# A change to a kernel

A Trainium2 kernel in raw Bass. Each change is traced through the code before it is run; then its result is given, and at the end why.

## The inputs

From the reference program:

~~~python
D_MODEL = 1024
BATCH = 1
SEQ = 256
DEPTH = 2
N_MIXERS = 2
N_CONV_LAYERS = (DEPTH + 1) // 2
N_SSD_LAYERS = DEPTH // 2
RMS_EPS = 1e-6
FFN_RESIDUAL_WEIGHT = 0.5
D_FF = 2816
SC_WIDTH = 3
SSD_EXPAND = 2
D_INNER = SSD_EXPAND * D_MODEL
SSD_HEAD_DIM = 64
SSD_HEADS = D_INNER // SSD_HEAD_DIM
SSD_GROUPS = 8
SSD_HPG = SSD_HEADS // SSD_GROUPS
D_STATE = 128
SSD_CONV_WIDTH = 4
SSD_CONV_DIM = D_INNER + 2 * SSD_GROUPS * D_STATE
SSD_IN_DIM = D_INNER + SSD_CONV_DIM + SSD_HEADS
SSD_CHUNK = 128
N_MEM = 256
XA_HEADS = 4
XA_HEAD_DIM = D_MODEL // XA_HEADS
kernel_name = "hybrid_shortconv_ssd_macaron_memxattn"
~~~

The reference program's inputs, by name, type and shape:

~~~text
x: float32 [1, 256, 1024]
mem: float32 [1, 256, 1024]
ffn_norm: float32 [2, 2, 1024]
ffn_w_gate_up: float32 [2, 2, 1024, 5632]
ffn_w_down: float32 [2, 2, 2816, 1024]
mix_norm: float32 [2, 1024]
conv_w_in: float32 [1, 1024, 3072]
conv_kernel: float32 [1, 3, 1024]
conv_w_out: float32 [1, 1024, 1024]
ssd_w_in: float32 [1, 1024, 6176]
ssd_conv_kernel: float32 [1, 4, 4096]
ssd_conv_bias: float32 [1, 4096]
ssd_dt_bias: float32 [1, 32]
ssd_a_log: float32 [1, 32]
ssd_d_skip: float32 [1, 32]
ssd_gate_norm: float32 [1, 2048]
ssd_w_out: float32 [1, 2048, 1024]
xa_norm: float32 [2, 1024]
xa_mem_norm: float32 [2, 1024]
xa_w_q: float32 [2, 1024, 1024]
xa_w_kv: float32 [2, 1024, 2048]
xa_w_o: float32 [2, 1024, 1024]
final_norm: float32 [1024]
~~~

## The kernel

This version passes the check below. Parts that the changes do not touch are left out, as marked.

~~~python
from contextlib import ExitStack
import numpy as np
import concourse.bass as bass
from concourse import mybir
F32 = mybir.dt.float32
F32R = mybir.dt.float32r
ALU = mybir.AluOpType
ACT = mybir.ActivationFunctionType
AX = mybir.AxisListType
P = 128
SEQ = 256
D_MODEL = 1024
# ... lines 13 to 18 left out
GROUPS = 8
HPG = 4
HD = 64
SSD_HEADS = GROUPS * HPG
CHUNK = 128
# ... lines 24 to 28 left out
UNIT_W = KT * P
DOWN_W = FT // 2 * P
SLOTS = 4
# ... lines 32 to 40 left out
C_DSKIP = C_ALOG + SSD_HEADS
C_EYE = C_DSKIP + SSD_HEADS
C_TRI = C_EYE + P
C_MASK = C_TRI + P
C_ALL = C_MASK + P
NORM_MIX0, NORM_XA0, NORM_MIX1, NORM_XA1, NORM_FINAL, NORM_MEM = 1, 2, 5, 6, 8, 9
PHASES = [
    ("gu0", 44, UNIT_W), ("down0", 16, DOWN_W), ("conv_in", 24, UNIT_W), ("conv_out", 8, UNIT_W),
    ("q0", 8, UNIT_W), ("k0", 8, UNIT_W), ("v0", 8, UNIT_W), ("o0", 8, UNIT_W),
    ("gu1", 44, UNIT_W), ("down1", 16, DOWN_W), ("gu2", 44, UNIT_W), ("down2", 16, DOWN_W),
    ("z", 16, UNIT_W), ("xbc", 32, UNIT_W), ("ssd_out", 16, UNIT_W),
    ("q1", 8, UNIT_W), ("k1", 8, UNIT_W), ("v1", 8, UNIT_W), ("o1", 8, UNIT_W),
    ("gu3", 44, UNIT_W), ("down3", 16, DOWN_W),
]
LAST_NORM = 8
def plan():
    first, uses, n, used = {}, {}, 0, [0] * 4
    for name, units, _ in PHASES:
        first[name], uses[name] = n, list(used)
# ... lines 60 to 64 left out
    return first, uses, n
def trunk(nc, x_t, mem_t, small, w_gu, w_down, w_conv_in, w_conv_out, w_z, w_xbc, w_dt, w_ssd_out,
          w_q, w_k, w_v, w_o, out_t):
    first, uses, n_units = plan()
# ... lines 69 to 71 left out
    with ExitStack() as ctx:
# ... lines 73 to 77 left out
        def f32_at(name, cols, offset):
            return nc.alloc_sbuf_tensor_at(name, [P, cols], F32, offset=offset)[:, :]
        def sem(name):
            return ctx.enter_context(nc.semaphore(name))
        x = sb("x", [P, KT, SEQ])
        h_hi, h_lo = sb("h_hi", [P, KT, SEQ], F32R), sb("h_lo", [P, KT, SEQ], F32R)
        (a_hi, a_hi_at), (a_lo, a_lo_at) = (sb_at(n, [P, FT, SEQ], F32R) for n in ("a_hi", "a_lo"))
        raw = sb("raw", [P, SLOTS, DOWN_W])
        w_hi, w_hi_at = zip(*(sb_at(f"w_hi{s}", [P, DOWN_W], F32R) for s in range(SLOTS)))
        w_lo, w_lo_at = zip(*(sb_at(f"w_lo{s}", [P, DOWN_W], F32R) for s in range(SLOTS)))
# ... lines 88 to 93 left out
        decay = nc.alloc_sbuf_tensor_at("decay", [P, GROUPS, 2, HPG * CHUNK], F32, offset=mark + (-mark) % 32)
# ... lines 95 to 103 left out
        m = over("m", [P, 2 * HPG * CHUNK])
        wdt = over("wdt", [P, KT, SSD_HEADS])
        assert at[0] <= nc.sbuf_base
        cst = sb("cst", [P, C_ALL])
        ones = sb("ones", [P, P])
        eye_r, mask_r = (sb(n, [P, P], F32R) for n in ("eye_r", "mask_r"))
        ssq, sq = sb("ssq", [P, SEQ]), sb("sq", [P, SEQ])
        root, var, rms, rms_k, rms_mem = sb("root", [P, SEQ]), sb("var", [P, SEQ]), sb("rms", [P, SEQ]), sb("rms_k", [P, SEQ]), sb("rms_mem", [P, SEQ])
        t1_all, t2_all, gate_all = (sb(n, [P, 2, SEQ]) for n in ("t1", "t2", "gate"))
        t1, t2, gate = ([t[:, i] for i in range(2)] for t in (t1_all, t2_all, gate_all))
        padded = sb("padded", [P, 4 + SEQ])
        acc = [sb(f"acc{i}", [P, SEQ]) for i in range(2)]
        pt_hi, pt_lo = a_hi[:, 16:18, :], a_lo[:, 16:18, :]
        tile = 4 * SEQ
        m = [m[:, :], f32_at("m1", 2 * HPG * CHUNK, a_hi_at + 16 * tile)]
        c_t = [f32_at(f"c_t{i}", SEQ, at_) for i, at_ in enumerate((a_hi_at + 20 * tile, a_hi_at + 21 * tile, a_lo_at + 20 * tile))]
# ... lines 120 to 125 stand in the diff
        normed = [t[:, i] for t in (t1_all, t2_all, gate_all, xd) for i in range(2)]
        first_squares = [t[:, i] for t in (t1_all, t2_all) for i in range(2)]
        y_off, xs = t1
        y = [t2_all, sb("y1", [P, 2, GW])]
        sq_y, zs = sq, gate_all
        var_y, rms_y = sb("var_y", [P, 2]), sb("rms_y", [P, 2])
        rms_n, var_n, root_n, sum_y, root_y = (sb(n, [P, 2]) for n in ("rms_n", "var_n", "root_n", "sum_y", "root_y"))
        H = SSD_HEADS
        d = {n: sb("dt_" + n, [P, 2, H]) for n in ("sp", "nacum")}
        for i, n in enumerate(("x", "abs", "e", "u", "ln", "c", "inv", "da")):
            c0 = UNIT_W + SEQ + i % 2 * 2 * H
            d[n] = raw[:, i // 2, c0:c0 + 2 * H].rearrange("p (c h) -> p c h", c=2)
        a_exp, e_acum, dsd, rest = (sb(n, [P, H]) for n in ("a_exp", "e_acum", "dsd", "rest"))
        tri = cst[:, C_TRI:C_TRI + P]
        bank = [ctx.enter_context(nc.psum_tensor(f"bank{i}", [P, 512], F32)) for i in range(8)]
        mem_in, gain_in, cst_in, dt_in = sem("mem_in"), sem("gain_in"), sem("cst_in"), sem("dt_in")
        x_in = [sem(f"x_in{c}") for c in range(KT // 2)]
        square_ready = sem("square_ready")
        landed = [sem(f"landed{s}") for s in range(SLOTS)]
        hi_ready, lo_ready = sem("hi_ready"), sem("lo_ready")
        unit_done = sem("unit_done")
        evac = [sem(f"evac{b}") for b in range(4)]
        silu_ready = sem("silu_ready")
        ahi_ready, a_ready = sem("ahi_ready"), sem("a_ready")
        x_ready = sem("x_ready")
        hhi_ready, h_ready = sem("hhi_ready"), sem("h_ready")
        ssq_step, ss_done = sem("ssq_step"), sem("ss_done")
        consts = sem("consts")
        var_ready, root_ready = sem("var_ready"), sem("root_ready")
        small_var_ready, small_root_ready = sem("small_var_ready"), sem("small_root_ready")
        ones_set, pads_set = sem("ones_set"), sem("pads_set")
        dve_step, act_step, pool_step = sem("dve_step"), sem("act_step"), sem("pool_step")
        mem_val, mem_hi, mem_lo = sem("mem_val"), sem("mem_hi"), sem("mem_lo")
        kv_hi = sem("kv_hi")
        s_done, max_ready, exp_ready, probs_ready = sem("s_done"), sem("max_ready"), sem("exp_ready"), sem("probs_ready")
        pt_done, pthi_ready, pt_ready = sem("pt_done"), sem("pthi_ready"), sem("pt_ready")
        o_done, ohi_ready, o_ready = sem("o_done"), sem("ohi_ready"), sem("o_ready")
# ... lines 163 to 169 stand in the diff
        state_done, st_ready = sem("state_done"), sem("st_ready")
        yoff_ready, ysum_ready, rmsy_ready = sem("yoff_ready"), sem("ysum_ready"), sem("rmsy_ready")
        y_done, yo_done, zs_ready, y_ready, ysq_ready, yn_ready = (
            sem(n) for n in ("y_done", "yo_done", "zs_ready", "y_ready", "ysq_ready", "yn_ready"))
        yt_done, yhi_ready, yt_ready = sem("yt_done"), sem("yhi_ready"), sem("yt_ready")
        out_ready, out_landed = sem("out_ready"), sem("out_landed")
        def at_least(eng, s, value):
            if isinstance(value, int) and value <= 0:
                return
# ... lines 179 to 184 stand in the diff
            return t % banks, uses[phase][t % banks] + t // banks
        FFN_A = {0: 0, 1: FT + KT + KT, 2: 2 * FT + 2 * KT, 3: 3 * FT + 3 * KT}
        CONV_A, Q_A = FT, {0: FT + KT, 1: 3 * FT + 2 * KT}
        X_COUNT = {"down0": 0, "conv_out": KT, "down1": 2 * KT, "down2": 3 * KT, "down3": 4 * KT}
        OUT_NORM = {"down0": 1, "conv_out": 2, "o0": 3, "down1": 4, "down2": 5, "ssd_out": 6, "o1": 7, "down3": 8}
        SS_INDEX = {0: 0, "mem": 1, 1: 2, 2: 3, 3: 4, 4: 5, 5: 6, 6: 7, 7: 8, 8: 9}
        def ssq_count(b):
# ... lines 192 to 201 left out
        SSD_STEPS = 4 * (GROUPS + 3) + 2
        SSD_UNITS = 4 * GROUPS + KT
        block = ctx.enter_context(nc.Block())
        @block.sync
        def _(sp):
            sp.dma_start(cst[:, 0:C_CONVK], small[:, 0:C_CONVK]).then_inc(gain_in, 16)
            def load(n, src, i=0):
                at_least(sp, lo_ready, n - SLOTS + 1 + SLOTS * i)
                sp.dma_start(raw[:, n % SLOTS, 0:width[n]], src).then_inc(landed[n % SLOTS], 16)
            def load_x(c):
                sp.dma_start(x[:, 2 * c:2 * c + 2, :], x_t[:, 2 * c:2 * c + 2, :]).then_inc(x_in[c], 16)
            def load_phase(name, w, units):
                n0 = first[name]
# ... lines 215 to 221 left out
                if name == "gu0":
                    sp.dma_start(cst[:, C_CONVK:C_ALL], small[:, C_CONVK:C_ALL]).then_inc(cst_in, 16)
                    sp.dma_start(mem[:, :, :], mem_t).then_inc(mem_in, 16)
# ... lines 225 to 227 left out
                else:
                    with sp.Fori(1, units // SLOTS) as i:
# ... lines 230 to 232 left out
            whole = {"conv_in": w_conv_in, "conv_out": w_conv_out, "z": w_z, "xbc": w_xbc, "ssd_out": w_ssd_out}
            for name, units, _ in PHASES:
# ... lines 235 to 238 left out
                if name == "ssd_out":
                    sp.dma_start(mem[:, :, :], mem_t).then_inc(mem_in, 16)
                if name == "down1":
                    sp.dma_start(wdt[:, :, :], w_dt).then_inc(dt_in, 16)
            for k in range(KT):
                sp.wait_ge(out_ready, k + 1)
                sp.dma_start(out_t[:, k, :], a_out(k)).then_inc(out_landed, 16)
            sp.wait_ge(out_landed, 16 * KT)
        @block.scalar
        def _(act):
            def copy(out, in_, scale=1.0):
                return nc.scalar.activation(out, in_, ACT.Copy, scale=scale)
            def split(n, i=0):
# ... lines 252 to 255 left out
                at_least(act, unit_done, n - SLOTS + 1 + SLOTS * i)
                copy(w_hi[s][:, 0:width[n]], raw[:, s, 0:width[n]]).then_inc(hi_ready, 1)
# ... lines 258 to 260 left out
            def new_h(b, k):
                copy(h_hi[:, k, :], x[:, k, :], gain(b, k)).then_inc(hhi_ready, 1)
            def a_part(j, count, src, signal, i=None):
                act.wait_ge(*signal)
                copy(a_hi[:, j, :], src).then_inc(ahi_ready, 1)
            def ffn_unit(f, n, s, i, j_of, opening=False):
# ... lines 267 to 276 left out
                else:
                    copy(j_of(a_hi), t2[q][:, :]).then_inc(ahi_ready, 1)
# ... lines 279 to 299 left out
            def conv():
                n0 = first["conv_in"]
                for t in range(3 * KT):
# ... lines 303 to 305 left out
                    if t % 3 == 2:
                        b, use = bank_use("conv_in", t)
                        act.wait_ge(evac[b], use + 1)
                        copy(a_hi[:, t // 3, :], t2[t // 3 % 2][:, :]).then_inc(ahi_ready, 1)
                project_out("conv_out", 1)
            def attention(layer):
                n0 = first[f"q{layer}"]
                for s in range(24):
# ... lines 314 to 316 left out
                    for h in range(HEADS):
                        if s == 11 + 2 * h:
                            act.wait_ge(max_ready, HEADS * layer + h + 1)
                            for tt in range(2):
                                nc.scalar.activation(probs[h][:, tt, :], bank[5][:, tt * 256:tt * 256 + 256], ACT.Exp,
                                                     bias=neg_mx[:, tt:tt + 1], accum_out=tot[:, tt:tt + 1]).then_inc(exp_ready, 1)
                        if s == 19 + 2 * h:
                            o_part(layer, h)
                    if s < KT:
                        act.wait_ge(mem_val, KT * layer + s + 1)
                        copy(mn_hi[:, s, :], gate[s % 2][:, :]).then_inc(mem_hi, 1)
                        b, use = bank_use(f"q{layer}", s)
                        act.wait_ge(evac[b], use + 1)
                        copy(a_hi[:, KT + s, :], t2[s % 2][:, :]).then_inc(ahi_ready, 1)
                    elif s < 2 * KT:
                        act.wait_ge(unit_done, n0 + s + 1)
                        copy(k_hi[:, s - KT, :], bank[s % 4][:, 0:N_MEM]).then_inc(kv_hi, 1)
                    elif s % 2:
                        act.wait_ge(unit_done, n0 + s + 1)
                        c = (s - 2 * KT) // 2
                        for mt in range(2):
                            copy(v_hi[:, mt, c * 256:c * 256 + 256], bank[2 * (c % 2) + mt][:, 0:256]).then_inc(kv_hi, 1)
# ... lines 339 to 343 left out
            def pt_part(layer, h):
                act.wait_ge(pt_done, HEADS * layer + h + 1)
                at_least(act, o_done, HEADS * layer + h)
                copy(pt_hi[:, :, :], bank[6][:, 0:512].rearrange("p (a n) -> p a n", a=2)).then_inc(pthi_ready, 1)
            def o_part(layer, h):
                act.wait_ge(o_done, HEADS * layer + h + 1)
                copy(a_hi[:, 2 * h:2 * h + 2, :], bank[7][:, 0:512].rearrange("p (a n) -> p a n", a=2)).then_inc(ohi_ready, 1)
            def decays(l):
                g, c = l // 2, l % 2
                act.wait_ge(l_done, l + 1)
                for r in range(HPG):
                    hd = g * HPG + r
                    ins = nc.scalar.activation(decay[:, g, c, r * P:r * P + P], bank[5 + l % 2][:, r * P:r * P + P],
                                               ACT.Exp, bias=d["nacum"][:, c, hd:hd + 1])
                ins.then_inc(decay_ready, 1)
            def ssd():
                nz = first["z"]
                lcount = 0
                for s in range(16):
# ... lines 363 to 367 left out
                    if s == 1:
                        act.wait_ge(dt_x, 1)
                        nc.scalar.activation(d["e"][:, :, :], d["abs"][:, :, :], ACT.Exp, scale=-1.0).then_inc(dt_e, 1)
                        nc.scalar.activation(a_exp[:, :], cst[:, C_ALOG:C_ALOG + H], ACT.Exp).then_inc(dt_e, 1)
                        act.wait_ge(dt_u, 1)
                        nc.scalar.activation(d["ln"][:, :, :], d["u"][:, :, :], ACT.Ln).then_inc(dt_ln, 1)
                    if s % 2:
                        act.wait_ge(unit_done, nz + s + 1)
                        g = s // 2
                        for tt in range(2):
                            b = 2 * (g % 2) + tt
                            copy(z[:, tt, g * GW:g * GW + GW], bank[b][:, 0:GW], rms_n[:, tt:tt + 1]).then_inc(evac[b], 1)
                    if s == 2:
                        act.wait_ge(acum_ready, 2)
                        nc.scalar.activation(e_acum[:, :], d["nacum"][:, 1, :], ACT.Exp, scale=-1.0).then_inc(acum_exp, 1)
                        nc.scalar.activation(dsd[:, :], rest[:, :], ACT.Exp).then_inc(acum_exp, 1)
# ... lines 384 to 388 left out
                for k in range(KT):
                    act.wait_ge(normed_ready, k + 1)
                    copy(h_hi[:, k, :], normed[k]).then_inc(hhi_ready, 1)
                nx = first["xbc"]
                for t in range(SSD_STEPS):
                    G, q = divmod(t, 4)
                    if t < SSD_UNITS:
                        split(nx + t + AHEAD)
                    g = G - 4
                    if 0 <= g < GROUPS and q == 1:
                        act.wait_ge(yt_done, g + 1)
                        for u in range(2):
                            j = 2 * g + u
                            copy(a_hi[:, j, :], bank[5][:, u * SEQ:u * SEQ + SEQ], col(C_GATE, j)).then_inc(yhi_ready, 1)
                    if G < GROUPS:
                        act.wait_ge(unit_done, nx + t + 1)
                        at_least(act, xbc_ready, t - 1)
                        nc.scalar.activation(acc[t % 2][:, :], bank[q][:, 0:SEQ], ACT.Identity, bias=col(C_SSDB, t),
                                             scale=col(C_SSDK, 4 * t + 3)).then_inc(conv_begun, 1)
                    if 0 < t <= 4 * GROUPS:
                        silu_xbc(*divmod(t - 1, 4))
                    g = G - 2
                    if 0 <= g < GROUPS and q == 2:
                        act.wait_ge(state_done, g + 1)
                        at_least(act, yo_done, g)
                        copy(state, bank[4][:, 0:GW]).then_inc(st_ready, 1)
                    g = G - 1
                    if 0 <= g < GROUPS:
                        if q == 1:
                            act.wait_ge(cb_done, 2 * g + 2)
                            at_least(act, state_done, g - 1)
                            copy(b_nat[g % 2], bank[6][:, 256:384]).then_inc(bn_ready, 1)
                        if q == 2:
                            act.wait_ge(xt_done, g + 1)
                            at_least(act, y_done, g)
                            at_least(act, xs_ready, g)
                            copy(xn[:, :, :], bank[5][:, :].rearrange("p (a n) -> p a n", a=2)).then_inc(xn_ready, 1)
                            at_least(act, y_added, g)
                            for r in range(HPG):
# ... lines 428 to 433 stand in the diff
                            at_least(act, y_ready, g)
                            nc.scalar.activation(zs[:, :, :], z[:, :, g * GW:g * GW + GW], ACT.Silu).then_inc(zs_ready, 1)
                    g = G - 3
                    if 0 <= g < GROUPS and q == 1:
                        act.wait_ge(y_ready, g + 1)
                        for c in range(2):
                            if g or c:
# ... lines 441 to 447 left out
            def silu_xbc(G, q):
                b, use = bank_use("xbc", q)
                act.wait_ge(evac[b], use + G + 1)
                if q == 0:
                    at_least(act, cb_done, 2 * G)
                elif q == 1:
                    at_least(act, yo_done, G - 2)
                else:
                    at_least(act, xt_done, G)
                out = c_t[G % 3] if q == 1 else act_xbc[q]
# ... lines 458 to 471 left out
            copy(eye_r[:, :], cst[:, C_EYE:C_EYE + P]).then_inc(consts, 1)
            copy(mask_r[:, :], cst[:, C_MASK:C_MASK + P]).then_inc(consts, 1)
# ... lines 474 to 483 left out
        def _(dve):
            chain = [0]
            def step(ins):
                chain[0] += 1
                ins.then_inc(dve_step, 1)
                dve.wait_ge(dve_step, chain[0])
            def tt(out, a, b, op=ALU.mult):
                return nc.vector.tensor_tensor(out, a, b, op)
            def stt(out, a, scalar, b, op0=ALU.mult, op1=ALU.mult):
                return nc.vector.scalar_tensor_tensor(out=out, in0=a, scalar=scalar, in1=b, op0=op0, op1=op1)
            def rest_of(lo, value, hi):
                return tt(lo, value, hi.bitcast(F32), ALU.subtract)
# ... lines 496 to 501 left out
            def new_h(b, k):
                dve.wait_ge(hhi_ready, H_FIRST[b] + k + 1)
                stt(h_lo[:, k, :], x[:, k, :], gain(b, k), h_hi[:, k, :].bitcast(F32), op1=ALU.subtract).then_inc(h_ready, 1)
            def norm(b, out=None):
                dve.wait_ge(ss_done, SS_INDEX[b] + 1)
                out = (rms if out is None else out)[:, :]
                nc.vector.tensor_scalar(var[:, :], bank[4][:, 0:SEQ], 1.0 / D_MODEL, EPS, ALU.mult, ALU.add).then_inc(var_ready, 1)
                dve.wait_ge(root_ready, SS_INDEX[b] + 1)
                inverse_root(out, var[:, :], root[:, :])
            def inverse_root(out, v, root_v):
                step(nc.vector.reciprocal(out, root_v))
                step(tt(root_v, v, out))
                step(tt(root_v, root_v, out))
# ... lines 515 to 518 left out
            def ffn_unit(f, n, s, i, j, opening=False):
# ... lines 520 to 526 left out
                if not up:
                    at_least(dve, silu_ready, FT * f + j - 1)
                    tt(t1[q][:, :], bank[b][:, 0:SEQ], rms[:, :]).then_inc(evac[b], 1)
                else:
                    dve.wait_ge(silu_ready, FT * f + j + 1)
                    at_least(dve, a_ready, FFN_A[f] + j - 1)
                    tt(t2[q][:, :], bank[b][:, 0:SEQ], gate[q][:, :]).then_inc(evac[b], 1)
# ... lines 534 to 546 left out
            def project_out(phase, per_tile, banks, with_scale):
                n0 = first[phase]
                for k in range(KT):
# ... lines 550 to 553 left out
                    if with_scale:
                        tt(acc[k % 2][:, :], bank[b][:, 0:SEQ], rms_k[:, :]).then_inc(evac[b], 1)
                        dve.wait_ge(evac[b], use + 1)
                        tt(x[:, k, :], x[:, k, :], acc[k % 2][:, :], ALU.add).then_inc(x_ready, 1)
                    else:
                        tt(x[:, k, :], bank[b][:, 0:SEQ], x[:, k, :], ALU.add).then_inc(evac[b], 1)
# ... lines 560 to 565 left out
            def conv():
                n0 = first["conv_in"]
                for t in range(3 * KT):
# ... lines 569 to 575 left out
                    if q == 0:
                        tt(t1[0][:, :], bank[b][:, 0:SEQ], rms_k[:, :]).then_inc(evac[b], 1)
# ... lines 578 to 580 left out
                    elif q == 1:
                        tt(padded[:, 2:2 + SEQ], bank[b][:, 0:SEQ], t1[0][:, :]).then_inc(evac[b], 1)
                        split(n0 + t + AHEAD)
                        dve.wait_ge(evac[b], use + 1)
                        step(nc.vector.tensor_scalar(acc[0][:, :], padded[:, 0:SEQ], col(C_CONVK, 3 * j), None, ALU.mult))
                        for w in range(1, 3):
                            step(stt(acc[0][:, :], padded[:, w:w + SEQ], col(C_CONVK, 3 * j + w), acc[0][:, :], op1=ALU.add))
                    else:
                        at_least(dve, a_ready, CONV_A + j - 1)
                        tt(t2[j % 2][:, :], bank[b][:, 0:SEQ], acc[0][:, :]).then_inc(evac[b], 1)
# ... lines 591 to 593 left out
            def softmax_max(layer, h):
# ... lines 595 to 598 left out
                nc.vector.tensor_scalar(neg_mx[:, :], mx[:, :], -1.0, None, ALU.mult).then_inc(max_ready, 1)
            def softmax_norm(layer, h):
                dve.wait_ge(exp_ready, 2 * (HEADS * layer + h) + 2)
                step(nc.vector.reciprocal(inv_tot[:, :], tot[:, :]))
                for t in range(2):
                    nc.vector.tensor_scalar(probs[h][:, t, :], probs[h][:, t, :], inv_tot[:, t:t + 1], None,
                                            ALU.mult).then_inc(probs_ready, 1)
# ... lines 606 to 612 left out
            def attention(layer):
                n0 = first[f"q{layer}"]
                for s in range(24):
# ... lines 616 to 624 left out
                    if s < KT:
# ... lines 626 to 629 left out
                        stt(gate[s % 2][:, :], mem[:, s, :], gain(NORM_MEM + layer, s), rms_mem[:, :]).then_inc(mem_val, 1)
                        dve.wait_ge(unit_done, n0 + s + 1)
                        b, use = bank_use(f"q{layer}", s)
                        at_least(dve, a_ready, Q_A[layer] + s - 1)
                        tt(t2[s % 2][:, :], bank[b][:, 0:SEQ], rms_k[:, :]).then_inc(evac[b], 1)
# ... lines 635 to 650 left out
                            cols = slice(c * 256, c * 256 + 256)
                            rest_of(v_lo[:, mt, cols], bank[b][:, 0:256], v_hi[:, mt, cols]).then_inc(evac[b], 1)
                        if s > 16:
                            pt_part(layer, (s - 17) // 2)
                        split(n0 + s + AHEAD)
                    for h in range(HEADS):
                        if s == 11 + 2 * h:
# ... lines 658 to 665 stand in the diff
                    step(stt(d["x"][:, c, :], bank[7][:, c * H:c * H + H], rms_n[:, c:c + 1],
                             cst[:, C_DTB:C_DTB + H], op1=ALU.add))
                stt(d["abs"][:, :, :], d["x"][:, :, :], -1.0, d["x"][:, :, :], op1=ALU.max).then_inc(dt_x, 1)
                dve.wait_ge(dt_e, 2)
                nc.vector.tensor_scalar(d["u"][:, :, :], d["e"][:, :, :], 1.0, None, ALU.add).then_inc(dt_u, 1)
                dve.wait_ge(dt_u, 1)
                step(stt(d["c"][:, :, :], d["u"][:, :, :], -1.0, d["e"][:, :, :], op0=ALU.add, op1=ALU.subtract))
                step(nc.vector.reciprocal(d["inv"][:, :, :], d["u"][:, :, :]))
                step(tt(d["c"][:, :, :], d["c"][:, :, :], d["inv"][:, :, :]))
                dve.wait_ge(dt_ln, 1)
                step(tt(d["c"][:, :, :], d["ln"][:, :, :], d["c"][:, :, :], ALU.subtract))
                step(stt(d["sp"][:, :, :], d["x"][:, :, :], 0.0, d["c"][:, :, :], op0=ALU.max, op1=ALU.add))
                for c in range(2):
                    ins = stt(d["da"][:, c, :], d["sp"][:, c, :], -1.0, a_exp[:, :])
                ins.then_inc(da_ready, 1)
            def acum_chain():
                dve.wait_ge(acum_done, 1)
                nc.vector.tensor_scalar(d["nacum"][:, :, :], bank[7][:, 64:64 + 2 * H].rearrange("p (c h) -> p c h", c=2),
                                        -1.0, None, ALU.mult).then_inc(acum_ready, 1)
                dve.wait_ge(acum_ready, 1)
                tt(rest[:, :], bank[7][:, 128:128 + H], d["nacum"][:, 0, :], ALU.add).then_inc(acum_ready, 1)
            def ssd():
                nz = first["z"]
                for s in range(16):
                    split(nz + s + AHEAD)
                    if s == 0:
                        norm(NORM_MIX1)
                        nc.vector.tensor_scalar(var_n[:, :], bank[4][:, 256:260].rearrange("p (a b) -> p a b", a=2)[:, :, 0],
                                                1.0 / D_MODEL, EPS, ALU.mult, ALU.add).then_inc(small_var_ready, 1)
# ... lines 695 to 700 left out
                    if s == 3:
                        dve.wait_ge(acum_exp, 2)
                        tt(dsd[:, :], dsd[:, :], d["sp"][:, 0, :]).then_inc(dsd_ready, 1)
                        dve.wait_ge(dsd_ready, 1)
                    if s >= 4 and s < 12:
                        k = s - 4
                        stt(normed[k], x[:, k, :], gain(NORM_MIX1, k), rms[:, :]).then_inc(normed_ready, 1)
# ... lines 708 to 711 left out
                nx = first["xbc"]
                for t in range(SSD_STEPS):
                    G, q = divmod(t, 4)
                    g = G - 4
                    if 0 <= g < GROUPS and q == 1:
                        dve.wait_ge(yhi_ready, 2 * g + 2)
                        for u in range(2):
# ... lines 719 to 724 stand in the diff
                        dve.wait_ge(conv_begun, t + 1)
                        o = acc[t % 2]
                        for w in range(3):
                            late = 3 - w
                            ins = stt(o[:, late:SEQ], bank[q][:, 0:SEQ - late], col(C_SSDK, 4 * t + w), o[:, late:SEQ], op1=ALU.add)
                            if w < 2:
# ... lines 731 to 742 stand in the diff
                    if 0 <= g < GROUPS and q == 2:
                        dve.wait_ge(xd_ready, g + 1)
                        at_least(dve, yt_done, g - 1)
                        dve.wait_ge(y_done, g + 1)
                        tt(y[g % 2][:, :, :], bank[7][:, :].rearrange("p (a n) -> p a n", a=2), xd[:, :, :], ALU.add).then_inc(y_added, 1)
                    g = G - 1
                    if 0 <= g < GROUPS:
                        if q == 1:
# ... lines 751 to 774 stand in the diff
                    tt(x[:, k, :], bank[b][:, k // 4 * SEQ:k // 4 * SEQ + SEQ], x[:, k, :], ALU.add).then_inc(evac[b], 1)
                    split(nx + SSD_UNITS + k + AHEAD)
                    new_h(OUT_NORM["ssd_out"], k)
            nc.vector.memset(ones[:, :], 1.0).then_inc(ones_set, 1)
            step(nc.vector.memset(padded[:, 0:4], 0.0))
            dve.wait_ge(gain_in, 16)
            for k in range(KT):
                if k == 2:
# ... lines 783 to 799 left out
            for k in range(KT):
                stt(a_out(k), x[:, k, :], gain(NORM_FINAL, k), rms[:, :]).then_inc(out_ready, 1)
        @block.gpsimd
        def _(pool):
            steps = [0]
            chain = [0]
            def square_sum(src, k):
                if k == 0:
                    nc.gpsimd.tensor_tensor(ssq[:, :], src, src, ALU.mult).then_inc(ssq_step, 1)
                    steps[0] += 1
                    return
                nc.gpsimd.tensor_tensor(sq[:, :], src, src, ALU.mult).then_inc(ssq_step, 1)
# ... lines 812 to 841 left out
            def inverse_root_y():
                def step(ins, done=pool_step):
                    ins.then_inc(done, 1)
                    if done is pool_step:
                        chain[0] += 1
                        pool.wait_ge(pool_step, chain[0])
                r, v, w = rms_y[:, :], var_y[:, :], root_y[:, :]
                step(nc.gpsimd.tensor_scalar(v, sum_y[:, :], 1.0 / GW, EPS, ALU.mult, ALU.add))
                step(nc.gpsimd.tensor_scalar(r.bitcast(mybir.dt.int32), v.bitcast(mybir.dt.int32), -0.5, float(0x5f3759df), ALU.mult, ALU.add))
                for i in range(3):
                    step(nc.gpsimd.tensor_tensor(w, v, r, ALU.mult))
                    step(nc.gpsimd.tensor_tensor(w, w, r, ALU.mult))
# ... lines 854 to 861 stand in the diff
                        at_least(pool, yn_ready, 2 * g)
                        inverse_root_y()
                    g = G - 3
                    if 0 <= g < GROUPS and q == 0:
                        pool.wait_ge(yoff_ready, g + 1)
                        pool.wait_ge(y_added, g + 1)
                        nc.gpsimd.tensor_tensor(y[g % 2][:, 1, :], y[g % 2][:, 1, :], y_off, ALU.add).then_inc(ysum_ready, 1)
                        pool.wait_ge(ysum_ready, g + 1)
                        pool.wait_ge(zs_ready, g + 1)
                        nc.gpsimd.tensor_tensor(y[g % 2][:, :, :], y[g % 2][:, :, :], zs[:, :, :], ALU.mult).then_inc(y_ready, 1)
# ... lines 872 to 892 left out
        def _(pe):
            def mm(out, lhs, rhs, start, stop, check=False):
                return nc.tensor.matmul(out, lhs, rhs, start=start, stop=stop, skip_group_check=check)
            def three(out, lh, ll, rh, rl, start, stop, check=False):
                mm(out, lh, rh, start, False, check)
                mm(out, lh, rl, False, False, check)
                return mm(out, ll, rh, False, stop, check)
            def half(out, k):
                return out[:, k // 4 * SEQ:k // 4 * SEQ + SEQ]
            def unit(n, out, blocks, k0, r_hi, r_lo, start, stop, i=0, ready=None, check=False):
                s = n % SLOTS
                pe.wait_ge(lo_ready, n + 1 + SLOTS * i)
                for k in range(blocks):
# ... lines 906 to 908 left out
                    ins = three(out[:, 0:SEQ], w_hi[s][:, w], w_lo[s][:, w], r_hi[:, k0 + k, :], r_lo[:, k0 + k, :],
                                start and k == 0, stop and k == blocks - 1, check)
                ins.then_inc(unit_done, 1)
            def norm(b):
                pe.wait_ge(ssq_step, ssq_count(b))
                at_least(pe, var_ready, SS_INDEX[b])
                ins = mm(bank[4][:, 0:SEQ], ones[:, :], ssq[:, :], True, True)
                if b == NORM_MIX1:
                    for t in range(2):
                        ins = mm(bank[4][:, 256 + 2 * t:258 + 2 * t], ssq[:, t * P:t * P + P], ones[:, 0:2], True, True)
                ins.then_inc(ss_done, 1)
            def free(phase, t, banks=4, i=0):
                b, use = bank_use(phase, t, banks)
                at_least(pe, evac[b], use + i)
                return bank[b]
            def ffn(f):
                b = {0: 0, 1: 3, 2: 4, 3: 7}[f]
                n0, name = first[f"gu{f}"], f"gu{f}"
# ... lines 927 to 934 left out
                n0 = first[name]
# ... lines 936 to 1019 left out
            def output_tile(layer, t, k0, k1):
                n = first[f"o{layer}"] + t
# ... lines 1022 to 1024 left out
                for k in range(k0, k1):
# ... lines 1026 to 1028 left out
                    ins = three(bank[t % 4][:, 0:SEQ], w_hi[n % SLOTS][:, w], w_lo[n % SLOTS][:, w], a_hi[:, k, :], a_lo[:, k, :],
# ... lines 1030 to 1036 left out
            def decays(l):
                g, c = l // 2, l % 2
                at_least(pe, decay_ready, l - 1)
                out = bank[5 + l % 2]
                mm(out[:, :].rearrange("p (r n) -> p r n", r=HPG), eye_r[:, :], mask_r[:, :].unsqueeze(1).broadcast_to((P, HPG, CHUNK)), True, False, True)
                for r in range(HPG):
                    hd = g * HPG + r
                    ins = mm(out[:, r * P:r * P + P], d["da"][:, c, hd:hd + 1].broadcast_to((P, P)), tri, False, r == HPG - 1, True)
                ins.then_inc(l_done, 1)
            def ssd():
                nz = first["z"]
                lcount = 0
                for s in range(16):
# ... lines 1050 to 1056 left out
                    if s == 0:
                        norm(NORM_MIX1)
                        pe.wait_ge(dt_in, 16)
                        for t in range(2):
                            lt = slice(t * P, t * P + P)
                            for k in range(KT):
                                for part in (h_hi, h_lo):
                                    ins = mm(bank[7][:, t * H:t * H + H], part[:, k, lt].bitcast(F32), wdt[:, k, :],
                                             k == 0 and part is h_hi, k == KT - 1 and part is h_lo)
                        ins.then_inc(dt_done, 1)
                    if s == 2:
                        pe.wait_ge(da_ready, 1)
                        for cc in range(2):
                            mm(bank[7][:, 64 + cc * H:64 + cc * H + H], tri, d["da"][:, cc, :], True, True)
                        mm(bank[7][:, 128:128 + H], ones[:, :], d["da"][:, 0, :], True, True).then_inc(acum_done, 1)
# ... lines 1072 to 1075 left out
                nx = first["xbc"]
                for t in range(SSD_STEPS):
                    G, q = divmod(t, 4)
                    if G < GROUPS:
                        unit(nx + t, free("xbc", t), KT, 0, h_hi, h_lo, True, True, ready=(h_ready, H_EXTRA) if t == 0 else None)
                    elif t < SSD_UNITS:
                        k = t - 4 * GROUPS
# ... lines 1083 to 1085 left out
                    g = G - 1
                    if 0 <= g < GROUPS and q == 0:
                        pe.wait_ge(xbc_ready, 4 * g + 2)
                        at_least(pe, m_ready, 2 * g)
                        at_least(pe, bn_ready, g)
                        if g == 0:
                            pe.wait_ge(decay_ready, 16)
                        for c in range(2):
                            lc = slice(c * P, c * P + P)
                            ins = mm(bank[6][:, c * P:c * P + P], act_xbc[0][:, lc], c_t[g % 3][:, lc], True, True)
                        ins.then_inc(cb_done, 1)
                        nc.tensor.transpose(bank[6][:, 256:384], act_xbc[0][:, 0:P], cst[:, C_EYE:C_EYE + P]).then_inc(cb_done, 1)
                    g = G - 4
                    if 0 <= g < GROUPS and q == 0:
                        pe.wait_ge(yn_ready, 2 * g + 2)
                        pe.wait_ge(xn_ready, min(g + 3, GROUPS))
# ... lines 1102 to 1109 stand in the diff
                        at_least(pe, y_added, g)
                        pe.wait_ge(bn_ready, g + 1)
                        pe.wait_ge(xs_ready, g + 1)
                        at_least(pe, yoff_ready, g)
                        pe.wait_ge(small_var_ready, 1)
                        mm(bank[4][:, 0:GW], b_nat[g % 2], xs, True, True).then_inc(state_done, 1)
                        pe.wait_ge(m_ready, 2 * g + 2)
                        pe.wait_ge(xn_ready, g + 1)
                        for c in range(2):
                            for r in range(HPG):
                                mc = slice(c * 512 + r * P, c * 512 + r * P + P)
                                xc = slice(r * HD, r * HD + HD)
                                ins = mm(bank[7][:, c * GW + r * HD:c * GW + r * HD + HD], m[g % 2][:, mc], xn[:, c, xc], True, True)
                        ins.then_inc(y_done, 1)
                    if 0 <= g < GROUPS and q == 3:
                        pe.wait_ge(st_ready, g + 1)
                        mm(bank[4][:, 256:512], c_t[g % 3][:, P:2 * P], state, True, True).then_inc(yo_done, 1)
                    g = G - 1
                    if 0 <= g < GROUPS and q == 1:
                        pe.wait_ge(xbc_ready, 4 * g + 4)
                        if g == 0:
                            pe.wait_ge(decay_ready, 16)
                        at_least(pe, yt_ready, 2 * (g - 2))
                        for c in range(2):
                            for u in range(2):
                                ins = nc.tensor.transpose(bank[5][:, c * 256 + u * P:c * 256 + u * P + P],
                                                          act_xbc[2 + u][:, c * P:c * P + P], cst[:, C_EYE:C_EYE + P])
                        ins.then_inc(xt_done, 1)
                for k in range(KT):
                    out = bank[k] if k < 4 else free("ssd_out", k)
                    unit(nx + SSD_UNITS + k, half(out, k), KT, KT, a_hi, a_lo, False, True,
                         ready=(yt_ready, 0) if k == 0 else None, check=True)
            pe.wait_ge(ones_set, 1)
            ffn(0)
            pe.wait_ge(cst_in, 16)
            pe.wait_ge(consts, 2)
            project_conv = first["conv_in"]
            project("conv_in", NORM_MIX0, 3 * KT)
            for t in range(KT):
                unit(first["conv_out"] + t, free("conv_out", t), KT, 0, a_hi, a_lo, True, True,
                     ready=(a_ready, CONV_A) if t == 0 else None)
            attention(0)
            ffn(1)
            ffn(2)
            ssd()
            attention(1)
            ffn(3)
# ... lines 1157 to 1169 left out
def _rows(v):
    return np.broadcast_to(v.reshape(1, -1), (P, v.size))
def kernel(**inputs):
# ... lines 1173 to 1176 left out
    conv_in = t["conv_w_in"][0].reshape(D_MODEL, 3, KT, P)[:, [1, 2, 0]].transpose(0, 2, 1, 3).reshape(D_MODEL, 3 * D_MODEL)
    ssd_in = t["ssd_w_in"][0]
    xbc = ssd_in[:, D_INNER:D_INNER + 4096].reshape(D_MODEL, 32, P)
    order = [i for g in range(GROUPS) for i in (16 + g, 24 + g, 2 * g, 2 * g + 1)]
# ... lines 1181 to 1191 left out
        np.eye(P, dtype=np.float32), upper, np.tril(np.full((P, P), MASKED, np.float32), -1)], axis=1)
    arrays = {
        "x_t": t["x"][0].T.reshape(KT, P, SEQ).transpose(1, 0, 2),
# ... lines 1195 to 1198 left out
        "w_conv_in": _units(conv_in),
# ... lines 1200 to 1212 left out
    out = nc.dram_tensor("out_t", (P, KT, SEQ), F32, kind="ExternalOutput").ap()
    trunk(nc, *args, out)
    got = run_bass_kernel_spmd(nc, [arrays], core_ids=[0]).results[0]["out_t"]
    return np.asarray(got).transpose(2, 1, 0).reshape(1, SEQ, D_MODEL)
~~~

## The check

Each version is built for the chip and then run in the instruction-level simulator with its race detector on. The run must end, and the outputs must be finite and agree with the reference within bounds. A version can fail by a data race, a semaphore race, a deadlock, NaN or inf, wrong values, a read of memory that it has not written, or a refusal by the build. The simulator fills memory that was never written with NaN and refuses most reads of bytes that still belong to an earlier tile.

## Change 1, to the kernel above

~~~diff
--- before.py
+++ after.py
@@ -120,6 +120,7 @@
         mx, neg_mx, tot, inv_tot = (sb(n, [P, 2]) for n in ("mx", "neg_mx", "tot", "inv_tot"))
         act_xbc = [raw[:, s, UNIT_W:UNIT_W + SEQ] for s in range(4)]
         b_nat = [f32_at(f"b_nat{i}", P, at_ + 4 * UNIT_W) for i, at_ in enumerate((w_hi_at[0], w_lo_at[0]))]
+        rms_diagonal = [f32_at(f"rms_diagonal{i}", P, at_ + 4 * UNIT_W) for i, at_ in enumerate((w_hi_at[1], w_lo_at[1]))]
         state = f32_at("state", GW, w_hi_at[2] + 4 * UNIT_W)
         xn = sb("xn", [P, 2, GW])
         xd = sb("xd", [P, 2, GW])
@@ -163,7 +164,7 @@
         dt_done, dt_x, dt_e, dt_u, dt_ln, dt_a = (sem(n) for n in ("dt_done", "dt_x", "dt_e", "dt_u", "dt_ln", "dt_a"))
         da_ready = sem("da_ready")
         acum_done, acum_ready, acum_exp, dsd_ready = sem("acum_done"), sem("acum_ready"), sem("acum_exp"), sem("dsd_ready")
-        l_done, decay_ready = sem("l_done"), sem("decay_ready")
+        l_done, decay_ready, weight_ready = sem("l_done"), sem("decay_ready"), sem("weight_ready")
         normed_ready, conv_begun, xbc_ready, y_added = (sem(n) for n in ("normed_ready", "conv_begun", "xbc_ready", "y_added"))
         cb_done, bn_ready, m_ready = sem("cb_done"), sem("bn_ready"), sem("m_ready")
         xt_done, xn_ready, xd_ready, xs_ready = sem("xt_done"), sem("xn_ready"), sem("xd_ready"), sem("xs_ready")
@@ -179,6 +180,8 @@
             eng.wait_ge(s, value)
         def gain(b, k):
             return cst[:, C_GAIN + b * KT + k:C_GAIN + b * KT + k + 1]
+        def heads_over(t, g):
+            return t[:, g * HPG:g * HPG + HPG].unsqueeze(2).broadcast_to((P, HPG, HD))
         def col(c0, i):
             return cst[:, c0 + i:c0 + i + 1]
         def bank_use(phase, t, banks=4):
@@ -428,6 +431,12 @@
                                 ins = copy(xd[:, :, r * HD:r * HD + HD], bank[5][:, :].rearrange("p (a n) -> p a n", a=2)[:, :, r * HD:r * HD + HD],
                                            col(C_DSKIP, g * HPG + r))
                             ins.then_inc(xd_ready, 1)
+                    g = G - 3
+                    if 0 <= g < GROUPS and q == 3:
+                        act.wait_ge(rmsy_ready, g + 1)
+                        at_least(act, yt_done, g)
+                        for c in range(2):
+                            copy(rms_diagonal[c], cst[:, C_EYE:C_EYE + P], rms_y[:, c:c + 1]).then_inc(yn_ready, 1)
                     g = G - 2
                     if 0 <= g < GROUPS:
                         if q == 1:
@@ -658,8 +667,6 @@
                             softmax_norm(layer, h)
                 o_part(layer, 3)
                 project_out(f"o{layer}", 1, 4, False)
-            def heads_over(t, g):
-                return t[:, g * HPG:g * HPG + HPG].unsqueeze(2).broadcast_to((P, HPG, HD))
             def dt_chain():
                 dve.wait_ge(dt_done, 1)
                 for c in range(2):
@@ -719,6 +726,12 @@
                             j = 2 * g + u
                             stt(a_lo[:, j, :], bank[5][:, u * SEQ:u * SEQ + SEQ], col(C_GATE, j),
                                 a_hi[:, j, :].bitcast(F32), op1=ALU.subtract).then_inc(yt_ready, 1)
+                    g = G - 3
+                    if 0 <= g < GROUPS and q == 0:
+                        dve.wait_ge(yo_done, g + 1)
+                        at_least(dve, y_ready, g)
+                        tt(y_off.rearrange("p (r n) -> p r n", r=HPG),
+                           bank[4][:, 256:512].rearrange("p (r n) -> p r n", r=HPG), heads_over(e_acum, g)).then_inc(yoff_ready, 1)
                     if t < SSD_UNITS and q != 3:
                         split(nx + t + AHEAD)
                     if G < GROUPS:
@@ -731,12 +744,6 @@
                                 step(ins)
                             else:
                                 ins.then_inc(evac[q], 1)
-                    g = G - 3
-                    if 0 <= g < GROUPS and q == 3:
-                        dve.wait_ge(rmsy_ready, g + 1)
-                        for c in range(2):
-                            nc.vector.tensor_scalar(y[g % 2][:, c, :], y[g % 2][:, c, :], rms_y[:, c:c + 1], None,
-                                                    ALU.mult).then_inc(yn_ready, 1)
                     if t < SSD_UNITS and q == 3:
                         split(nx + t + AHEAD)
                     g = G - 2
@@ -751,24 +758,12 @@
                             dve.wait_ge(bn_ready, g + 1)
                         if q in (1, 2):
                             c = q - 1
-                            dve.wait_ge(decay_ready, 2 * g + 2)
+                            dve.wait_ge(weight_ready, 2 * g + 2)
                             at_least(dve, y_done, g - 1)
-                            for r in range(HPG):
-                                hd = g * HPG + r
-                                ins = stt(m[g % 2][:, c * 512 + r * P:c * 512 + r * P + P], decay[:, g, c, r * P:r * P + P],
-                                          d["sp"][:, c, hd:hd + 1], bank[6][:, c * P:c * P + P])
+                            ins = tt(m[g % 2][:, c * 512:c * 512 + 512].rearrange("p (r n) -> p r n", r=HPG),
+                                     decay[:, g, c, :].rearrange("p (r n) -> p r n", r=HPG),
+                                     bank[6][:, c * P:c * P + P].unsqueeze(1).broadcast_to((P, HPG, CHUNK)))
                             ins.then_inc(m_ready, 1)
-                        if q == 2:
-                            dve.wait_ge(xn_ready, g + 1)
-                            at_least(dve, state_done, g)
-                            tt(xs.rearrange("p (r n) -> p r n", r=HPG),
-                               xn[:, 0, :].rearrange("p (r n) -> p r n", r=HPG), heads_over(dsd, g)).then_inc(xs_ready, 1)
-                    g = G - 3
-                    if 0 <= g < GROUPS and q == 0:
-                        dve.wait_ge(yo_done, g + 1)
-                        at_least(dve, y_ready, g)
-                        tt(y_off.rearrange("p (r n) -> p r n", r=HPG),
-                           bank[4][:, 256:512].rearrange("p (r n) -> p r n", r=HPG), heads_over(e_acum, g)).then_inc(yoff_ready, 1)
                 for k in range(KT):
                     dve.wait_ge(unit_done, nx + SSD_UNITS + k + 1)
                     b, use = bank_use("ssd_out", k)
@@ -854,8 +849,22 @@
                     step(nc.gpsimd.tensor_scalar(w, w, -0.5, 1.5, ALU.mult, ALU.add))
                     step(nc.gpsimd.tensor_tensor(r, w, r, ALU.mult), rmsy_ready if i == 2 else pool_step)
             def ssd():
+                pool.wait_ge(da_ready, 1)
+                for l in range(2 * GROUPS):
+                    pool.wait_ge(decay_ready, l + 1)
+                    factor = decay[:, l // 2, l % 2, :].rearrange("p (r n) -> p r n", r=HPG)
+                    dt = d["sp"][:, l % 2, l // 2 * HPG:l // 2 * HPG + HPG].unsqueeze(2).broadcast_to((P, HPG, CHUNK))
+                    nc.gpsimd.tensor_tensor(factor, factor, dt, ALU.mult).then_inc(weight_ready, 1)
                 for t in range(SSD_STEPS):
                     G, q = divmod(t, 4)
+                    g = G - 1
+                    if 0 <= g < GROUPS and q == 2:
+                        pool.wait_ge(xn_ready, g + 1)
+                        if g == 0:
+                            pool.wait_ge(dsd_ready, 1)
+                        at_least(pool, state_done, g)
+                        nc.gpsimd.tensor_tensor(xs.rearrange("p (r n) -> p r n", r=HPG), xn[:, 0, :].rearrange("p (r n) -> p r n", r=HPG),
+                                                heads_over(dsd, g), ALU.mult).then_inc(xs_ready, 1)
                     g = G - 3
                     if 0 <= g < GROUPS and q == 2:
                         pool.wait_ge(ysq_ready, 2 * g + 2)
@@ -1102,8 +1111,8 @@
                         pe.wait_ge(xd_ready, min(g + 3, GROUPS))
                         for u in range(2):
                             for c in range(2):
-                                ins = nc.tensor.transpose(bank[5][:, u * SEQ + c * P:u * SEQ + c * P + P],
-                                                          y[g % 2][:, c, u * P:u * P + P], cst[:, C_EYE:C_EYE + P])
+                                ins = mm(bank[5][:, u * SEQ + c * P:u * SEQ + c * P + P], y[g % 2][:, c, u * P:u * P + P],
+                                         rms_diagonal[c], True, True)
                         ins.then_inc(yt_done, 1)
                     g = G - 2
                     if 0 <= g < GROUPS and q == 1:
~~~

### Trace

1. The hunks in order.
 - Allocation: `rms_diagonal[0..1]`, 128 fp32 columns each, at byte 4*UNIT_W of `w_hi[1]` and `w_lo[1]`.
 - Semaphores: `weight_ready` is added.
 - `heads_over` moves from the vector block to the trunk scope.
 - ACT, G-3, q 3: two copies of the identity scaled by `rms_y`, raising `yn_ready`.
 - DVE: the y_off product moves from the end of its step to before the split and convolution. The normalisation of `y` goes. The m product becomes one `tt` per c behind `weight_ready`. The xs product goes.
 - Pool: sixteen in-place products on `decay`, then xs at G-1, q 2.
 - PE: four transposes of `y` into bank 5 become matmuls with `rms_diagonal[c]`.

2. Placement of the diagonals. UNIT_W is 1024 columns. DOWN_W is 1408, given FT 22 from D_FF 2816. Each diagonal covers columns 1024..1151 of slot 1. `b_nat` uses slot 0 and `state` uses slot 2 columns 1024..1279, so nothing overlaps. Splits in z, xbc and ssd_out write `0:width[n]`, which is 1024. The earlier user of the tail is down2, whose PE reads precede the units ACT waits for through `unit_done` in z. The later user is down3, long after the PE reads. The new tensors take no new space.

3. Is a diagonal read before it is written or overwritten too early? ACT waits `rmsy_ready` g+1 and `at_least(act, yt_done, g)`, then raises `yn_ready` twice. PE at G-4, q 0 waits `yn_ready` 2g+2.
 - g=0: written at t=15, read at t=16.
 - g=1: ACT at t=19 needs `yt_done` 1, which PE gives at t=16.
 - g=7: ACT at t=43, PE at t=44, DVE's a_lo at t=45, the last of SSD_STEPS = 46.
 Each slot has one generation between writer and reader, and both directions are waited.

4. Is the matmul the same value as normalise then transpose? `mm(out, lhs, rhs)` gives lhs.T @ rhs. lhs is y[position, channel] and rhs is diag(rms) over positions, so out[channel, position] = y * rms for that position. Both operands are F32 in SBUF, and the output is 128 columns of bank 5. Each matmul is its own start and stop group. The Trainium skill's PSUM page says a first matmul clears bits over the bank but not data, so the other three quarters survive. The transform holds.

5. `y` is now left unnormalised; who else used the normalised form? Pool multiplies by `zs`, raising `y_ready`; ACT squares it, then PE reads it. PE's read follows `yn_ready`, itself behind `rmsy_ready`, `ysq_ready` and `y_ready`. The overwrite of `y[g%2]` by DVE waits `yt_done` g-1, covering group g-2. Pool's rewrite of `rms_y` still waits `yn_ready` 2g, now meaning that ACT has read it. The square lines 441 to 447 are left out, but ACT's own wait on `rmsy_ready` at q 3 puts Pool's read of the previous sums before the next squares.

6. Weighted decay. Pool loop l reads `decay[:, l//2, l%2]` after `decay_ready` l+1; ACT raises it once per l with the same index split. dt is `d["sp"][:, l%2, 4*(l//2) : +4]`, the heads g*HPG+r. l=0: g 0, c 0. l=7: g 3, c 1, heads 12..15. l=15: g 7, c 1, heads 28..31. `sp` is written through `step` and completed before the `da` products, so `da_ready` 1 covers it. DVE waits `weight_ready` 2g+2, covering both c of group g; the last value is 16. Only Pool raises it. All operands are in SBUF, so Pool's lack of PSUM access is respected, and no Pool product reads another's output.

7. The new m product: in0 is SBUF decay [P,4,128], in1 is bank 6 with a zero step over r, out is 512 columns of `m`. Only one tensor input is in PSUM. Indices agree with the former four products, with dt moved into decay. Order on bank 6: DVE at q 1 still waits `bn_ready` g+1, so ACT's read of columns 256:384 and PE's writes are done. PE's next write waits `m_ready` 2g and `bn_ready` g. No collision.

8. xs on Pool. It waits `xn_ready` g+1, `dsd_ready` 1 on the first trip, and `state_done` g for the previous PE read. `xs` is `t1[1]`, which is also `normed[1]`. Could DVE's earlier h_lo read of it still be pending, now that the writer is another engine? `xn_ready` 1 follows `xt_done`, then `xbc_ready` 4, then xbc units, the first of which waits `h_ready`; so h_hi and h_lo are complete. PE waits `xs_ready` g+1, and ACT's overwrite of `xn` waits `xs_ready` g. The deleted DVE wait on `xn_ready` guarded only the deleted product: DVE's read of `xd` has its own `xd_ready`.

9. The moved y_off. At t=4G, with g=G-3, DVE waits `yo_done` g+1, issued by PE at G-1, q 3, one step earlier. t=12: PE at t=11 needs its own unit 11, split ahead by DVE, and `st_ready` 1 from ACT at t=10. Could that need DVE work now behind the wait? ACT at t=10 needs `evac` of t=9 and `state_done` 1 from PE t=9, which needs `m_ready` 2 and `xs_ready` 1 from G=1. Nothing from t=12 is used. `e_acum` was waited for by DVE itself through `acum_exp`. Bank 4's next state write waits `yoff_ready`, and Pool's read of y_off is guarded by `y_ready` g. The move closes.

10. Cycles through Pool. Pool's decay loop needs only DVE's dt chain and the sixteen ACT decays; no printed line of the z phase waits for a Pool step behind it. Middle trip G=5:
 - Pool at t=22 does xs for group 4, needing `xn_ready` 5 (ACT t=22) and `state_done` 4 (PE t=21).
 - PE t=21 needs `xs_ready` 4 from Pool t=18, and `m_ready` 8 from DVE t=17 and 18.
 - Pool then runs the root for group 2, with ACT's squares from t=21.
 - ACT at t=23 takes `rmsy_ready` 3 and `yt_done` 2 from PE t=20, which needed `yn_ready` 4 from ACT t=19.
 ACT's xn at t=22 waits `xt_done` 5 from PE t=21, whose `yt_ready` 4 comes from DVE t=21 after ACT's a_hi copies at t=21. Every edge runs to an earlier or same step in consistent order. Last trip: xs for group 7 at t=34 and the diagonal at t=43 lie inside 46 steps.

11. Bank 5 remains ordered: PE's matmuls wait `xn_ready` and `xd_ready` min(g+3, 8), and the next x transposes wait `yt_ready`. `heads_over` is defined before both users, and `yn_ready` now has ACT as its only source.

12. Weighing: no fault was found. The riskiest new access is Pool's write of `xs` over memory that DVE read as `normed[1]`; it closes by `pool.wait_ge(xn_ready, g + 1)` through the `h_ready` chain. Second is ACT's reuse of the diagonals, closed by `at_least(act, yt_done, g)`. Left-out lines around ACT's squares are the remaining uncertainty. The forecast is a pass.

Verdict before the run: it passes the check (chance of passing: 87 in 100).

### Result

The version failed with a data race.

~~~text
PsumBankConflict: PSUM bank conflict (core 0): PE WRITE(bank5) and the earlier DVE READ(bank5) both use PSUM bank 5, partitions 0-31, and nothing orders them: the earlier instruction is DVE instruction #892 and engine PE is only synchronized with DVE instructions through #890.
Prior Instruction I-4563 : DVE TensorScalarPtr out=[dt.float32r@a_lo_set+2816:[[5632, 128], [1, 256]]] in=[dt.float32@bank5_set+256:[[512, 128], [1, 256]], dt.float32@cst_set+283:[[768, 128], [1, 1]], dt.float32@a_hi_set+2816:[[5632, 128], [1, 256]]] op0=AluOpType.mult reverse0=False op1=AluOpType.subtract reverse1=False apply_transpose=False is_tensor_scalar_addr=False is_scalar_tensor_tensor=True is_tensor_tensor_scan=False negate_second_output=False  update:S[yt_ready]++1
Current Instruction I-11393 :  PE Matmult wait:S[xd_ready]>=8 out=[dt.float32@bank5_set:[[512, 128], [1, 128]]] in=[dt.float32@rms_diagonal0_60_set:[[128, 128], [1, 128]], dt.float32@t2_set:[[512, 128], [1, 128]]] start_tensor_calc=True stop_tensor_calc=True tile_size=(128, 128) tile_position=(0, 0) 
~~~

## Trying a fix

The PE matmul reads `rms_diagonal0` and `t2_set`, the even `y`, and waits `xd_ready` 8: it is the first for g=6, at t=40. The DVE read writes `a_lo` at 2816 = 11*256, so j=11: g=5, u=1, at t=37. Up to g=5, the x transposes of group g+2 at t=4g+13 wait `yt_ready` 2g and cover the previous a_lo reads. No such transposes exist for g=6 or 7. There the old DVE `yn_ready`, raised at t=4g+15 after those reads, gave the order. The change raises `yn_ready` on ACT, which needs only `yt_done` from PE. The repair must give PE the completion of group g-1's two DVE reads before it writes bank 5. `yt_ready` 2g at this write states that for both tail groups; g=7 has the same gap.

~~~diff
--- before.py
+++ after.py
@@ -1108,4 +1108,5 @@
                     if 0 <= g < GROUPS and q == 0:
                         pe.wait_ge(yn_ready, 2 * g + 2)
+                        at_least(pe, yt_ready, 2 * g)
                         pe.wait_ge(xn_ready, min(g + 3, GROUPS))
                         pe.wait_ge(xd_ready, min(g + 3, GROUPS))
~~~

Two increments per group make `yt_ready` 12 cover g=5 before g=6 writes, and 14 cover g=6 before g=7. DVE raises them at t=37 and 41, after `yhi_ready` from ACT and `yt_done` 6 and 7, so PE at t=40 and 44 waits on no later work. For g up to 5 the count was already awaited, and no space is used. The remaining risk is another order that the DVE `yn_ready` or `xs_ready` used to carry; the printed bank 4, 6 and 7 waits hold. Chance of passing: 89 in 100.

The patched version passed the check.

The pass confirms that ordering the bank 5 write behind `yt_ready` 2g clears the message and that no second fault hid behind it, in the simulator; the patched version was not run on a chip. ACT's `yn_ready` also waits `rmsy_ready` from Pool, which the paragraph before the patch leaves out; for g=6 and g=7 the printed waits behind it reach DVE only as far as `yoff_ready` g+1, raised at t=4g+12, just before the a_lo reads at t=4g+13. The wait cures the fault and keeps the whole change. Up to g=5 it repeats an order already present, so it adds one only for g=6 and g=7, where it is needed.

## Why change 1 failed

The rule is from the message and the Trainium skill's PSUM page: a TensorE write and a VectorE read of one bank and quadrant must be kept apart. Before the change, DVE's in-order queue put the normalisation behind the a_lo reads, so PE's wait on `yn_ready` carried them too. On a chip an overlap raises `PSUM_COLLISION` and can corrupt `a_lo` (not run).

The trace in hindsight. Step 11 went wrong: "Bank 5 remains ordered: PE's matmuls wait `xn_ready` and `xd_ready` min(g+3, 8), and the next x transposes wait `yt_ready`." It assumed that x transposes still come between consecutive groups' products on every trip. Those two waits cover ACT's reads for `xn` and `xd`, not DVE's `stt` into `a_lo`. Running the tail would have shown it: the last x transposes, at t=33, require only `yt_ready` 10, and the products at t=40 and t=44 follow with no further x transposes.

Step 5 listed what the removed normalisation did to `y`, and step 11 noted that `yn_ready` now has ACT as its only source, but neither asked what DVE's increment had ordered besides `y` and `rms_y`. Step 3 checked the diagonal through g=7 but not bank 5 on the same trips. Step 12 then named the `xs` overwrite as the riskiest access, which the patched version leaves as it was and passes with.

To carry over. When a semaphore's increment moves to another engine, list the earlier reads and writes on the old engine that its in-order queue had been covering, and recheck each shared buffer and PSUM bank on every trip, the last ones included, where waits belonging to another stage of the pipeline have already ended.
